# Longer lag between the u and v halves of the PEER gather pipeline, with the gate weighing, the tile add and the gather issue moved to slot positions

A Trainium2 kernel in raw Bass, reviewed for correctness before it was run.

## The reference

~~~python
import jax, jax.numpy as jnp
from jax import lax
import numpy as np
D_MODEL = 1024
BATCH = 1
SEQ = 256
DEPTH = 2
GRID_W = 64
CTX_LEN = 256
HEAD_DIM = 64
ROPE_BASE = 10000.0
NORM_EPS = 1e-6
GN_EPS = 1e-5
NEG_INF = -1e30
NA_HEADS = D_MODEL // HEAD_DIM // 2
NA_ROWS = 8
NA_COLS = 16
RET_HEADS = D_MODEL // HEAD_DIM // 2
RET_CHUNK = 128
W_A = NA_HEADS * HEAD_DIM
W_B = RET_HEADS * HEAD_DIM
AB_SPLITS = (W_A, 2 * W_A, 3 * W_A, 3 * W_A + W_B, 3 * W_A + 2 * W_B, 3 * W_A + 3 * W_B)
AB_IN = 3 * W_A + 4 * W_B
AB_OUT = W_A + W_B
SWA_Q_HEADS = D_MODEL // HEAD_DIM
SWA_KV_HEADS = 4
SWA_WINDOW = 128
SWA_Q_W = SWA_Q_HEADS * HEAD_DIM
SWA_KV_W = SWA_KV_HEADS * HEAD_DIM
SWA_IN = SWA_Q_W + 2 * SWA_KV_W
SWA_OUT = SWA_Q_W
PEER_HEADS = 8
PEER_KEYS = 128
PEER_EXPERTS = PEER_KEYS * PEER_KEYS
PEER_TOPK = 16
PEER_QDIM = 256
PEER_BLOCK = 128
kernel_name = 'hybrid_na_retention_swa_peer'
def rms_norm(x, g):
    xf = x.astype(jnp.float32)
    y = xf * lax.rsqrt(jnp.mean(xf * xf, axis=-1, keepdims=True) + NORM_EPS)
    return (y * g.astype(jnp.float32)).astype(x.dtype)
def modulate(x, gain, shift, scale):
    return rms_norm(x, gain) * (1.0 + scale) + shift
def adaln(cond, w, b):
    return jnp.split(jax.nn.silu(cond) @ w + b, 6, axis=-1)
def axial_rope(n_tokens, head_dim):
    t = jnp.arange(n_tokens)
    row = (t // GRID_W).astype(jnp.float32)
    col = (t % GRID_W).astype(jnp.float32)
    n_freq = head_dim // 4
    inv_freq = jnp.power(ROPE_BASE, -jnp.arange(n_freq, dtype=jnp.float32) / n_freq)
    ang = jnp.concatenate([row[:, None] * inv_freq, col[:, None] * inv_freq], axis=-1)
    return jnp.cos(ang), jnp.sin(ang)
def apply_rope(x, cos, sin):
    half = x.shape[-1] // 2
    x1, x2 = x[..., :half], x[..., half:]
    c = cos[None, :, None, :].astype(x.dtype)
    s = sin[None, :, None, :].astype(x.dtype)
    return jnp.concatenate([x1 * c - x2 * s, x1 * s + x2 * c], axis=-1)
def context_attention(q, k, v, sink=None):
    B, L, Hq, d = q.shape
    Hkv = k.shape[2]
    G = Hq // Hkv
    s = jnp.einsum('bqkgd,blkd->bkgql', q.reshape(B, L, Hkv, G, d), k).astype(jnp.float32)
    if sink is not None:
        sink_col = jnp.broadcast_to(sink.reshape(Hkv, G, 1, 1).astype(jnp.float32), (B, Hkv, G, L, 1))
        s = jnp.concatenate([s, sink_col], axis=-1)
    p = jax.nn.softmax(s, axis=-1)[..., :L].astype(v.dtype)
    return jnp.einsum('bkgql,blkd->bqkgd', p, v).reshape(B, L, Hq, d)
def neighbourhood_attention(q, k, v, k_ctx, v_ctx, rpb):
    B, S, H, d = q.shape
    rows = S // GRID_W
    kr = min(NA_ROWS, rows)
    n_keys = kr * NA_COLS
    r = jnp.arange(rows)
    col = jnp.arange(GRID_W)
    key_rows = jnp.clip(r - kr // 2, 0, rows - kr)[:, None] + jnp.arange(kr)
    key_cols = jnp.clip(col - NA_COLS // 2, 0, GRID_W - NA_COLS)[:, None] + jnp.arange(NA_COLS)
    key_tok = (key_rows[:, None, :, None] * GRID_W + key_cols[None, :, None, :]).reshape(rows, GRID_W, n_keys)
    dr = key_rows - r[:, None] + (NA_ROWS - 1)
    dc = key_cols - col[:, None] + (NA_COLS - 1)
    bias = rpb[:, dr[:, None, :, None], dc[None, :, None, :]]
    bias = bias.reshape(H, rows, GRID_W, n_keys).transpose(1, 0, 2, 3)
    q_rows = q.reshape(B, rows, GRID_W, H, d).transpose(1, 0, 2, 3, 4)
    def one_row(args):
        q_r, tok_r, bias_r = args
        k_w = k[:, tok_r]
        v_w = v[:, tok_r]
        s_loc = jnp.einsum('bwhd,bwkhd->bhwk', q_r, k_w).astype(jnp.float32) + bias_r.astype(jnp.float32)
        s_ctx = jnp.einsum('bwhd,blhd->bhwl', q_r, k_ctx).astype(jnp.float32)
        p = jax.nn.softmax(jnp.concatenate([s_loc, s_ctx], axis=-1), axis=-1).astype(v.dtype)
        return (jnp.einsum('bhwk,bwkhd->bwhd', p[..., :n_keys], v_w)
                + jnp.einsum('bhwl,blhd->bwhd', p[..., n_keys:], v_ctx))
    out = lax.map(one_row, (q_rows, key_tok, bias))
    return out.transpose(1, 0, 2, 3, 4).reshape(B, S, H, d)
def retention_scan(q, k, v, log_gamma, state0):
    B, T, H, dk = q.shape
    dv = v.shape[-1]
    C = RET_CHUNK
    n = T // C
    to_chunks = lambda t: t.reshape(B, n, C, H, t.shape[-1]).transpose(1, 0, 3, 2, 4)
    i = jnp.arange(C, dtype=jnp.float32)
    diff = i[:, None] - i[None, :]
    lg = log_gamma[:, None, None]
    decay_intra = jnp.where(diff >= 0, jnp.exp(lg * jnp.maximum(diff, 0.0)), 0.0)
    decay_q = jnp.exp(log_gamma[:, None] * (i + 1.0))[None, :, :, None]
    decay_k = jnp.exp(log_gamma[:, None] * (C - 1.0 - i))[None, :, :, None]
    decay_chunk = jnp.exp(log_gamma * C)[None, :, None, None]
    def step(S, xs):
        qb, kb, vb = xs
        intra = jnp.einsum('bhid,bhjd->bhij', qb, kb) * decay_intra
        o = jnp.einsum('bhij,bhjv->bhiv', intra, vb) + jnp.einsum('bhid,bhdv->bhiv', qb * decay_q, S)
        S = S * decay_chunk + jnp.einsum('bhjd,bhjv->bhdv', kb * decay_k, vb)
        return S, o
    S_T, o = lax.scan(step, state0, (to_chunks(q), to_chunks(k), to_chunks(v)))
    return o.transpose(1, 0, 3, 2, 4).reshape(B, T, H, dv), S_T
def bidirectional_retention(q, k, v, log_gamma, state_fwd0, state_bwd0):
    o_f, s_f = retention_scan(q, k, v, log_gamma[0], state_fwd0)
    o_b, s_b = retention_scan(q[:, ::-1], k[:, ::-1], v[:, ::-1], log_gamma[1], state_bwd0)
    diag = jnp.einsum('bthd,bthd->bth', q, k).astype(jnp.float32)[..., None] * v.astype(jnp.float32)
    return o_f + o_b[:, ::-1] - diag, s_f, s_b
def retention_output(o, g):
    mu = jnp.mean(o, axis=-1, keepdims=True)
    oc = o - mu
    on = oc * lax.rsqrt(jnp.mean(oc * oc, axis=-1, keepdims=True) + GN_EPS)
    B, T = o.shape[0], o.shape[1]
    return (on.reshape(B, T, -1) * jax.nn.silu(g.astype(jnp.float32))).astype(g.dtype)
def mixer_na_retention(hx, hc, w_in, w_out, q_norm, k_norm, rpb, ret_log_decay, cos, sin, need_ctx):
    B, S, _ = hx.shape
    L = hc.shape[1]
    scale = HEAD_DIM ** -0.5
    def split(p, T):
        aq, ak, av, bq, bk, bv, bg = jnp.split(p, AB_SPLITS, axis=-1)
        heads = lambda t: t.reshape(B, T, -1, HEAD_DIM)
        return heads(aq), heads(ak), heads(av), heads(bq), heads(bk), heads(bv), bg
    aqx, akx, avx, bqx, bkx, bvx, bgx = split(hx @ w_in, S)
    aqc, akc, avc, bqc, bkc, bvc, bgc = split(hc @ w_in, L)
    aqx = rms_norm(aqx, q_norm) * scale
    akx = rms_norm(akx, k_norm)
    aqc = rms_norm(aqc, q_norm) * scale
    akc = rms_norm(akc, k_norm)
    oa_x = neighbourhood_attention(aqx, akx, avx, akc, avc, rpb)
    log_gamma = -jnp.exp(ret_log_decay.astype(jnp.float32))
    zeros = jnp.zeros((B, RET_HEADS, HEAD_DIM, HEAD_DIM), jnp.float32)
    ob_c, st_f, st_b = bidirectional_retention(bqc * scale, bkc, bvc, log_gamma, zeros, zeros)
    ob_x, _, _ = bidirectional_retention(apply_rope(bqx, cos, sin) * scale, apply_rope(bkx, cos, sin),
                                         bvx, log_gamma, st_f, st_b)
    yx = jnp.concatenate([oa_x.reshape(B, S, -1), retention_output(ob_x, bgx)], axis=-1) @ w_out
    if not need_ctx:
        return yx, None
    oa_c = context_attention(aqc, akc, avc)
    yc = jnp.concatenate([oa_c.reshape(B, L, -1), retention_output(ob_c, bgc)], axis=-1) @ w_out
    return yx, yc
def windowed_gqa(q, k, v, k_ctx, v_ctx, sink):
    B, S, Hq, d = q.shape
    Hkv = k.shape[2]
    G = Hq // Hkv
    L = k_ctx.shape[1]
    blk = SWA_WINDOW
    n = S // blk
    n_loc = 3 * blk
    def key_blocks(t):
        tp = jnp.pad(t, ((0, 0), (blk, blk), (0, 0), (0, 0))).reshape(B, n + 2, blk, Hkv, d)
        tb = jnp.concatenate([tp[:, :-2], tp[:, 1:-1], tp[:, 2:]], axis=2)
        return tb.transpose(1, 0, 2, 3, 4)
    kb, vb = key_blocks(k), key_blocks(v)
    qb = q.reshape(B, n, blk, Hkv, G, d).transpose(1, 0, 2, 3, 4, 5)
    i = jnp.arange(n)
    q_pos = i[:, None] * blk + jnp.arange(blk)[None, :]
    key_pos = i[:, None] * blk - blk + jnp.arange(n_loc)[None, :]
    mask = ((jnp.abs(q_pos[:, :, None] - key_pos[:, None, :]) <= SWA_WINDOW)
            & (key_pos[:, None, :] >= 0) & (key_pos[:, None, :] < S))
    sink_col = jnp.broadcast_to(sink.reshape(Hkv, G, 1, 1).astype(jnp.float32), (B, Hkv, G, blk, 1))
    def one_block(args):
        q_i, k_i, v_i, m_i = args
        s_loc = jnp.where(m_i, jnp.einsum('bqkgd,bskd->bkgqs', q_i, k_i).astype(jnp.float32), NEG_INF)
        s_ctx = jnp.einsum('bqkgd,blkd->bkgql', q_i, k_ctx).astype(jnp.float32)
        p = jax.nn.softmax(jnp.concatenate([s_loc, s_ctx, sink_col], axis=-1), axis=-1).astype(v.dtype)
        return (jnp.einsum('bkgqs,bskd->bqkgd', p[..., :n_loc], v_i)
                + jnp.einsum('bkgql,blkd->bqkgd', p[..., n_loc:n_loc + L], v_ctx))
    out = lax.map(one_block, (qb, kb, vb, mask))
    return out.transpose(1, 0, 2, 3, 4, 5).reshape(B, S, Hq, d)
def mixer_window_gqa(hx, hc, w_in, w_out, q_norm, k_norm, sink, cos, sin, need_ctx):
    B, S, _ = hx.shape
    L = hc.shape[1]
    scale = HEAD_DIM ** -0.5
    def split(p, T):
        q, k, v = jnp.split(p, (SWA_Q_W, SWA_Q_W + SWA_KV_W), axis=-1)
        return (q.reshape(B, T, SWA_Q_HEADS, HEAD_DIM), k.reshape(B, T, SWA_KV_HEADS, HEAD_DIM),
                v.reshape(B, T, SWA_KV_HEADS, HEAD_DIM))
    qx, kx, vx = split(hx @ w_in, S)
    qc, kc, vc = split(hc @ w_in, L)
    qx = apply_rope(rms_norm(qx, q_norm), cos, sin) * scale
    kx = apply_rope(rms_norm(kx, k_norm), cos, sin)
    qc = rms_norm(qc, q_norm) * scale
    kc = rms_norm(kc, k_norm)
    yx = windowed_gqa(qx, kx, vx, kc, vc, sink).reshape(B, S, -1) @ w_out
    if not need_ctx:
        return yx, None
    yc = context_attention(qc, kc, vc, sink).reshape(B, L, -1) @ w_out
    return yx, yc
def peer(h, w_q, sub_keys, u, v):
    B, T, D = h.shape
    q = (h @ w_q).reshape(B, T, PEER_HEADS, 2, PEER_QDIM // 2)
    s = jnp.einsum('bthpd,hpnd->bthpn', q, sub_keys).astype(jnp.float32)
    s1, i1 = lax.top_k(s[..., 0, :], PEER_TOPK)
    s2, i2 = lax.top_k(s[..., 1, :], PEER_TOPK)
    cand_s = (s1[..., :, None] + s2[..., None, :]).reshape(B, T, PEER_HEADS, PEER_TOPK * PEER_TOPK)
    cand_i = (i1[..., :, None] * PEER_KEYS + i2[..., None, :]).reshape(B, T, PEER_HEADS, PEER_TOPK * PEER_TOPK)
    top_s, pos = lax.top_k(cand_s, PEER_TOPK)
    idx = jnp.take_along_axis(cand_i, pos, axis=-1)
    gate = jax.nn.softmax(top_s, axis=-1)
    n_e = PEER_HEADS * PEER_TOPK
    nb = (B * T) // PEER_BLOCK
    hb = h.reshape(nb, PEER_BLOCK, D)
    ib = idx.reshape(nb, PEER_BLOCK, n_e)
    gb = gate.reshape(nb, PEER_BLOCK, n_e)
    def one_block(args):
        h_i, i_i, g_i = args
        act = jax.nn.gelu(jnp.einsum('td,ted->te', h_i, u[i_i]), approximate=False)
        return jnp.einsum('te,ted->td', (g_i * act).astype(h.dtype), v[i_i])
    return lax.map(one_block, (hb, ib, gb)).reshape(B, T, D)
def setup_inputs(seed: int = 0) -> dict:
    key = jax.random.key(seed)
    ks = jax.random.split(key, 24)
    f32 = jnp.float32
    n_even = (DEPTH + 1) // 2
    n_odd = DEPTH // 2
    nrm = lambda k, shape, s: jax.random.normal(k, shape, f32) * s
    base_decay = jnp.log(-jnp.log1p(-jnp.power(2.0, -5.0 - jnp.arange(RET_HEADS, dtype=f32))))
    return {
        'x': nrm(ks[0], (BATCH, SEQ, D_MODEL), 1.0),
        'c': nrm(ks[1], (BATCH, D_MODEL), 1.0),
        'ctx': nrm(ks[2], (BATCH, CTX_LEN, D_MODEL), 1.0),
        'c_ctx': nrm(ks[3], (D_MODEL,), 1.0),
        'mod_w': nrm(ks[4], (DEPTH, D_MODEL, 6 * D_MODEL), D_MODEL ** -0.5),
        'mod_b': nrm(ks[5], (DEPTH, 6 * D_MODEL), 0.02),
        'norm1_g': 1.0 + nrm(ks[6], (DEPTH, D_MODEL), 0.02),
        'norm2_g': 1.0 + nrm(ks[7], (DEPTH, D_MODEL), 0.02),
        'ab_w_in': nrm(ks[8], (n_even, D_MODEL, AB_IN), D_MODEL ** -0.5),
        'ab_w_out': nrm(ks[9], (n_even, AB_OUT, D_MODEL), AB_OUT ** -0.5),
        'na_q_norm': 1.0 + nrm(ks[10], (n_even, HEAD_DIM), 0.02),
        'na_k_norm': 1.0 + nrm(ks[11], (n_even, HEAD_DIM), 0.02),
        'na_rpb': nrm(ks[12], (n_even, NA_HEADS, 2 * NA_ROWS - 1, 2 * NA_COLS - 1), 0.1),
        'ret_log_decay': base_decay[None, None, :] + nrm(ks[13], (n_even, 2, RET_HEADS), 0.05),
        'swa_w_in': nrm(ks[14], (n_odd, D_MODEL, SWA_IN), D_MODEL ** -0.5),
        'swa_w_out': nrm(ks[15], (n_odd, SWA_OUT, D_MODEL), SWA_OUT ** -0.5),
        'swa_q_norm': 1.0 + nrm(ks[16], (n_odd, HEAD_DIM), 0.02),
        'swa_k_norm': 1.0 + nrm(ks[17], (n_odd, HEAD_DIM), 0.02),
        'swa_sink': nrm(ks[18], (n_odd, SWA_Q_HEADS), 0.5),
        'peer_w_q': nrm(ks[19], (DEPTH, D_MODEL, PEER_HEADS * PEER_QDIM), D_MODEL ** -0.5),
        'peer_sub_keys': nrm(ks[20], (DEPTH, PEER_HEADS, 2, PEER_KEYS, PEER_QDIM // 2), (PEER_QDIM // 2) ** -0.5),
        'peer_u': nrm(ks[21], (DEPTH, PEER_EXPERTS, D_MODEL), D_MODEL ** -0.5),
        'peer_v': nrm(ks[22], (DEPTH, PEER_EXPERTS, D_MODEL), 0.5),
    }
def reference(x, c, ctx, c_ctx, mod_w, mod_b, norm1_g, norm2_g, ab_w_in, ab_w_out, na_q_norm, na_k_norm,
              na_rpb, ret_log_decay, swa_w_in, swa_w_out, swa_q_norm, swa_k_norm, swa_sink,
              peer_w_q, peer_sub_keys, peer_u, peer_v):
    S = x.shape[1]
    cos, sin = axial_rope(S, HEAD_DIM)
    x_lat, x_ctx = x, ctx
    for l in range(DEPTH):
        need_ctx = l < DEPTH - 1
        sh1, sc1, g1, sh2, sc2, g2 = [m[:, None, :] for m in adaln(c, mod_w[l], mod_b[l])]
        ch1, cs1, cg1, ch2, cs2, cg2 = adaln(c_ctx, mod_w[l], mod_b[l])
        hx = modulate(x_lat, norm1_g[l], sh1, sc1)
        hc = modulate(x_ctx, norm1_g[l], ch1, cs1)
        j = l // 2
        if l % 2 == 0:
            yx, yc = mixer_na_retention(hx, hc, ab_w_in[j], ab_w_out[j], na_q_norm[j], na_k_norm[j],
                                        na_rpb[j], ret_log_decay[j], cos, sin, need_ctx)
        else:
            yx, yc = mixer_window_gqa(hx, hc, swa_w_in[j], swa_w_out[j], swa_q_norm[j], swa_k_norm[j],
                                      swa_sink[j], cos, sin, need_ctx)
        x_lat = x_lat + g1 * yx
        hx2 = modulate(x_lat, norm2_g[l], sh2, sc2)
        x_lat = x_lat + g2 * peer(hx2, peer_w_q[l], peer_sub_keys[l], peer_u[l], peer_v[l])
        if need_ctx:
            x_ctx = x_ctx + cg1 * yc
            hc2 = modulate(x_ctx, norm2_g[l], ch2, cs2)
            x_ctx = x_ctx + cg2 * peer(hc2, peer_w_q[l], peer_sub_keys[l], peer_u[l], peer_v[l])
    return x_lat
_drawn_inputs = setup_inputs
def setup_inputs(seed=0):
    import zlib
    import numpy as np
    out = dict(_drawn_inputs(seed))
    spreads = {}
    factors = {'na_q_norm': 5.492,
     'na_k_norm': 4.765,
     'na_rpb': 3.386,
     'swa_q_norm': 8.0,
     'swa_k_norm': 8.0,
     'swa_sink': 8.0}
    for name, (base, spread) in spreads.items():
        noise = np.random.default_rng([zlib.crc32(name.encode()), seed]).standard_normal(out[name].shape)
        drawn = base * np.exp(spread * noise) if base else spread * noise
        out[name] = __import__('jax').numpy.asarray(drawn.astype(out[name].dtype))
    for name, factor in factors.items():
        out[name] = (out[name] * factor).astype(out[name].dtype)
    return out
~~~

## The kernel before

This version passed the check below.

Parts that the change does not touch are left out, as marked.

~~~python
from contextlib import ExitStack
import numpy as np
import concourse.bass as bass
from concourse import mybir
ALU = mybir.AluOpType
ACT = mybir.ActivationFunctionType
AX = mybir.AxisListType.X
F32 = mybir.dt.float32
U32 = mybir.dt.uint32
P = 128
D = 1024
KC = D // P
TOK = 256
NT = 2 * TOK // P
HD = 64
GRID_W = 64
NA_ROWS, NA_COLS = 8, 16
WINDOW = 128
NEG = -1e30
LOWEST = -3.4e38
HEADS0 = 8
HEADS1, KV1 = 16, 4
BLK = 512
NW = 3
PH = 8
TOPK = 16
NU = 8
NV = 4
NR = 4
T_ID = 0
T_ROPE = T_ID + P
T_DIST = T_ROPE + 2 * 96
T_MASK = T_DIST + 2 * TOK
T_IOTA = T_MASK + 2 * TOK
T_END = T_IOTA + TOPK
def constant_table():
    t = np.zeros((P, T_END), np.float32)
    t[:, T_ID:T_ID + P] = np.eye(P)
    tok = np.arange(TOK)
    nf = HD // 4
    inv = np.power(10000.0, -np.arange(nf) / nf)
    ang = np.concatenate([(tok // GRID_W)[:, None] * inv, (tok % GRID_W)[:, None] * inv], axis=1)
    rope = np.concatenate([np.cos(ang), -np.sin(ang), np.sin(ang)], axis=1)
    t[:, T_ROPE:T_DIST] = rope.reshape(2, P, 96).transpose(1, 0, 2).reshape(P, 192)
    i, j = np.arange(TOK)[None, :], np.arange(TOK)[:, None]
    t[:, T_DIST:T_MASK] = (i - j).reshape(2, P, TOK).transpose(1, 0, 2).reshape(P, 2 * TOK)
    out = np.abs(i - j) > WINDOW
    t[:, T_MASK:T_IOTA] = np.where(out, NEG, 0.0).reshape(2, P, TOK).transpose(1, 0, 2).reshape(P, 2 * TOK)
    t[:, T_IOTA:] = np.arange(TOPK)
    return t
def bias_places():
    rows = TOK // GRID_W
    kr = min(NA_ROWS, rows)
    t = np.arange(TOK)
    r, c = t // GRID_W, t % GRID_W
    r0 = np.clip(r - kr // 2, 0, rows - kr)
    c0 = np.clip(c - NA_COLS // 2, 0, GRID_W - NA_COLS)
    dr = r[None, :] - r[:, None] + NA_ROWS - 1
    dc = c[None, :] - c[:, None] + NA_COLS - 1
    inside = ((r[None] >= r0[:, None]) & (r[None] < r0[:, None] + kr)
              & (c[None] >= c0[:, None]) & (c[None] < c0[:, None] + NA_COLS))
    return dr, np.where(inside, dc, 2 * NA_COLS - 1)
def spread(costs, first, last):
    total, at, out = sum(costs), 0.0, []
    for c in costs:
        out.append(first + int(at / total * (last - first)))
        at += c
    return out
def backbone(nc, a, out):
    with ExitStack() as ctx:
        def sb(name, shape, dt=F32):
            return ctx.enter_context(nc.sbuf_tensor(name, shape, dt))
        def sem(name):
            return ctx.enter_context(nc.semaphore(name))
        PASS = [(0, [2, 3]), (0, [0, 1]), (1, [0]), (1, [1])]
        NORM = [(0, [2, 3]), (0, [0, 1]), (1, [2, 3]), (1, [0]), (1, [1])]
        KIND0 = ["q", "k", "v", "rq", "rk", "rv", "gate"]
        UNITS, U_OF = [], []
# ... lines 79 to 87 left out
        NORMED, TURNED = ("q", "k", "kv"), ("q", "k", "kv", "rq", "rk")
        normed = [sum(u[3] in NORMED for u in UNITS[:n]) for n in range(len(UNITS) + 1)]
        turned = [sum(u[3] in TURNED for u in UNITS[:n]) for n in range(len(UNITS) + 1)]
        ITEMS, I_OF = [], []
# ... lines 92 to 95 left out
        XN_OF = np.cumsum([0] + [len(tl) for _, tl in NORM]).tolist()
        T_OF = np.cumsum([0] + [len(tl) for _, tl in PASS]).tolist()
        TILE = [(l, t) for l, tl in PASS for t in tl]
        RET = [0, HEADS0, 3 * HEADS0]
        RMS = {k: n for n, k in enumerate([("n1", 0), ("n2", 0), ("n1", 1), ("n2", 1), ("n1", 2), ("n1", 3),
                                           ("n1", 4), ("n2", 2), ("n2", 3)])}
        ROW = {k: n for n, k in enumerate([(p, w) for p in range(4) for w in ("g1", "g2", "A2", "sh2")
                                           if (p, w) != (3, "g2")])}
        VEC = {"g1": 2, "sh2": 3, "A2": 4, "g2": 5}
        X = sb("resid", [P, NT, D])
        W = sb("wring", [P, NW, 2048])
        G2 = sb("g2_rows", [P, 2, D])
        TB = sb("table", [P, T_END])
        VC = sb("vec_cols", [P, P])
        MC = [sb(f"mod_cols{l}", [P, 48, 2]) for l in range(2)]
        SC = sb("silu_c", [P, 2, KC])
        gains = sb("gains", [P, 4, HD])
        LG = sb("log_gamma", [P, 4, 16])
# ... lines 114 to 118 left out
        TOPV = sb("top_vals", [P, 3, 16, TOPK])
        TOPI = sb("top_idx", [P, 3, 16, TOPK], U32)
        spare = sb("spare", [P, 2, P])
        IDX = sb("idx", [P, NR, TOPK], U32)
        BEST = sb("best", [P, NR, TOPK])
        EXPS = sb("exps", [P, NR, TOPK])
        EZ = sb("exp_sum", [P, 3, NR])
        ri = sb("route_idx", [P, 3, TOPK], U32)
        rf = sb("route_idx_f", [P, 4, TOPK])
        rc = sb("route_cand", [P, 2, TOPK * TOPK])
        av_ = sb("act_w", [P, 3, 2, TOPK])
        diag = sb("diag", [P, NV, P])
        TMP = sb("tmp", [P, 512])
        UB = sb("u_rows", [P, NU, D])
        VB = sb("v_rows", [P, NV, D])
        H2 = sb("h2", [P, 3, D])
        AR = sb("arena", [P, 18432])
        PS = ctx.enter_context(nc.psum_tensor("ps", [P, 8, 512], F32))
# ... lines 137 to 139 left out
        QA = view(0, 2048, "p (w c n) -> p w c n", w=2, c=4)
        KA = view(2048, 4096, "p (w c n) -> p w c n", w=2, c=4)
        VA = view(6144, 4096, "p (w t n) -> p w t n", w=2, t=NT)
        SK = view(0, 2048, "p (h n) -> p h n", h=16)
# ... lines 144 to 146 left out
        O = view(10240, 2048, "p (t n) -> p t n", t=2)
        XN = O
        HT = view(12288, 2048, "p (k n) -> p k n", k=KC)
        M0 = 14336
        SQ = view(M0, 1024, "p (b n) -> p b n", b=2)
        QN = view(M0 + 1024, 1024, "p (b n) -> p b n", b=2)
        T1, T2 = AR[:, M0 + 2048:M0 + 2560], AR[:, M0 + 2560:M0 + 3072]
        PB = view(M0, 1024, "p (b n) -> p b n", b=2)
        PT = view(M0 + 1024, 1024, "p (b k n) -> p b k n", b=2, k=4)
        NB = view(M0 + 3072, 1024, "p (b t n) -> p b t n", b=2, t=2)
        ST = view(M0, 2048, "p (b w n) -> p b w n", b=2, w=2)
        DC = view(M0 + 2048, 1024, "p (w n) -> p w n", w=2)
        DT = view(M0 + 3072, 1024, "p (w n) -> p w n", w=2)
        OC = view(M0, 1024, "p (t n) -> p t n", t=2)
        G1 = AR[:, M0:M0 + 1024]
        YT = view(M0 + 1024, 1024, "p (b n) -> p b n", b=2)
        ROWS2 = view(M0 + 2048, 2048, "p (w n) -> p w n", w=2)
        MR = AR[0:2, M0 + 2048:M0 + 3072].rearrange("p (b n) -> p b n", b=2)
        QTB = view(M0, 512, "p (b n) -> p b n", b=2)
# ... lines 166 to 182 left out
        pq_mm, pq_ev, ps_mm, tp_done = sem("pq_mm"), sem("pq_ev"), sem("ps_mm"), sem("tp_done")
        routed, exps_done = sem("routed"), sem("exps_done")
        u_in = [sem(f"u_in{i}") for i in range(NU)]
        v_in = [sem(f"v_in{i}") for i in range(NV)]
        u_dot, act_done, w_ready = sem("u_dot"), sem("gelu_done"), sem("w_ready")
        dg_ready, v_used, tile_added, st_out = sem("diag_ready"), sem("v_used"), sem("tile_added"), sem("st_out")
        blocks = []
        def group(kind, l, n, b, split, freed):
# ... lines 191 to 236 left out
        def table_of(*parts):
# ... lines 238 to 241 left out
            return out
        S1 = TOPK * 8
        c1 = c_norm(1) + c_proj(1) + c_attn(1) + c_ret(1) + c_out(1) + c_prep(1)
        c3 = c_attn(3) + c_out(3) + c_prep(3)
        WINDOWS = [(0, 4), (4, 6)]
        READY = [3 + 1 + 2 * len(tl) + 5 for _, tl in PASS]
        BESIDE = {0: table_of((c_prep(0)[READY[0]:], 1, 19), (c1, 19, 14 * TOPK + 8),
                              ([3.4] * 24 + [1.0], 2 * S1, 3 * S1), (c_norm(2) + c_proj(2), 3 * S1, 3 * S1 + 24),
                              (c_norm(3) + c_proj(3), 3 * S1 + 26, 4 * S1 - 10)),
                  4: table_of((c_prep(2)[READY[2]:], 4 * S1 + 1, 4 * S1 + 13), (c3, 4 * S1 + 13, 4 * S1 + 6 * TOPK + 8))}
        def chain(*steps):
            for s in steps:
                yield from s
        def ready(p, steps):
            for _ in range(READY[p]):
                next(steps)
            return steps
        def steps_at(T0, slot, steps):
            for _ in range(BESIDE[T0].get(slot, 0)):
                next(steps)
        block = ctx.enter_context(nc.Block())
        @block.sync
        def _(sp):
            sp.dma_start(TB[:, :], a["table"]).then_inc(ld_tab, 16)
            sm = W[:, 2, :]
            sp.dma_start(sm[0:96, 0:P], a["mod_b"].rearrange("l (j p) -> (l j) p", p=P)).then_inc(ld_row, 16)
            sp.dma_start(sm[96:112, 0:P], a["norm1_g"].rearrange("l (j p) -> (l j) p", p=P)).then_inc(ld_row, 16)
            sp.dma_start(sm[112:128, 0:P], a["norm2_g"].rearrange("l (j p) -> (l j) p", p=P)).then_inc(ld_row, 16)
            sp.dma_start(sm[0:8, P:2 * P], a["c"].rearrange("b (j p) -> (b j) p", p=P)).then_inc(ld_row, 16)
            sp.dma_start(sm[8:16, P:2 * P], a["c_ctx"].rearrange("(j p) -> j p", p=P)).then_inc(ld_row, 16)
            src = {"mod": lambda l: a["mod_w"][l], "in": lambda l: (a["ab_w_in"], a["swa_w_in"])[l][0],
                   "out": lambda l: (a["ab_w_out"], a["swa_w_out"])[l][0], "wq": lambda l: a["peer_w_q"][l]}
            for n, (_, kind, l, b, split, half, _) in enumerate(blocks):
                if n == 2:
                    sp.wait_ge(setup_t, 2)
                if n >= NW:
                    sp.wait_ge(*blocks[n - NW][6])
                w = src[kind](l)
                if split == "K":
                    w = w[half * 512:(half + 1) * 512, b * BLK:(b + 1) * BLK]
                else:
                    w = w[:, b * BLK + half * 256:b * BLK + (half + 1) * 256]
                cols = 512 if split == "K" else 256
                sp.dma_start(W[:, n % NW, :].rearrange("p (k n) -> p k n", n=cols),
                             w.rearrange("(k p) n -> p k n", p=P)).then_inc(w_in[n % NW], 16)
            sp.wait_ge(tile_added, len(TILE))
            sp.dma_start(out.rearrange("b (t p) d -> p (b t) d", p=P), X[:, 0:2, :]).then_inc(st_out, 16)
            sp.wait_ge(st_out, 16)
        @block.gpsimd
        def _(pool):
            def gather(table, g, j, ring, nring, landed):
                nc.gpsimd.indirect_dma_start(
                    out=ring[:, j % nring, :], out_offset=None, in_=table,
                    in_offset=bass.IndirectOffsetOnAxis(ap=IDX[:, g % NR, j:j + 1], axis=0))\
                    .then_inc(landed[j % nring], 16)
            for T0, T1_ in WINDOWS:
                l = TILE[T0][0]
                for g in range(8 * T0, 8 * T1_ + 1):
                    if g < 8 * T1_:
                        pool.wait_ge(routed, g + 1)
                    for j in range(TOPK):
                        if g < 8 * T1_:
                            if TOPK * g + j >= NU:
                                pool.wait_ge(u_dot, TOPK * g + j - NU + 1)
                            gather(a[f"peer_u{l}"], g, j, UB, NU, u_in)
                        if g > 8 * T0:
                            if TOPK * (g - 1) + j >= NV:
                                pool.wait_ge(v_used, TOPK * (g - 1) + j - NV + 1)
                            gather(a[f"peer_v{l}"], g - 1, j, VB, NV, v_in)
        @block.tensor
        def _(pe):
            def turn(dst, src, n=P):
                return nc.tensor.transpose(dst, src, ident[0:n, 0:n])
            def ada(l):
                for b in range(12):
                    for half in range(2):
                        w = w_wait(pe, ("mod", l, b, half)).rearrange("p (k n) -> p k n", n=256)
                        for k in range(KC):
                            mm = nc.tensor.matmul(PS[0:2, b % 2, half * 256:(half + 1) * 256], SC[:, :, k], w[:, k, :],
                                                  start=k == 0, stop=k == KC - 1)
                        mm.then_inc(mod_mm, 1)
                        if half == 0 and b >= 1:
                            mod_turn(l, b - 1)
                        yield
                mod_turn(l, 11)
                yield
            def mod_turn(l, b):
                if l == 1 and b == 0:
                    pe.wait_ge(row_ev, ROW[1, "sh2"] + 1)
                pe.wait_ge(mod_row, 12 * l + b + 1)
                for jj in range(4):
                    j = 4 * b + jj
                    mm = turn(PS[:, 5, 2 * j:2 * j + 2], MR[:, b % 2, jj * P:(jj + 1) * P], 2)
                mm.then_inc(mod_tr, 1)
            def row(p, which):
                l, tl = PASS[p]
                c, v, n = tl[0] // 2, VEC[which], ROW[p, which]
                pe.wait_ge(mc_done, l + 1)
                if n:
                    pe.wait_ge(row_ev, n)
                for k in range(KC):
                    mm = nc.tensor.matmul(PS[:, 4 + k // 4, (k % 4) * P:(k % 4 + 1) * P],
                                          MC[l][:, v * KC + k, c:c + 1].broadcast_to([P, P]), ident, start=True, stop=True)
                mm.then_inc(row_mm, 1)
            def norm1(j):
                yield
                tl = NORM[j][1]
                nt = len(tl)
                pe.wait_ge(n1_xn, XN_OF[j + 1])
                pe.wait_ge(*[(mc_done, 1), (tp_done, 16), (tp_done, 32), (pr_ev, turned[U_OF[2][1]]),
# ... lines 352 to 362 left out
            def proj(j):
# ... lines 364 to 368 left out
                for u in range(u0, u1 + 2):
# ... lines 370 to 379 left out
                    m = u - 2
                    if m >= u0 and UNITS[m][3] in TURNED:
                        n = turned[m]
                        pe.wait_ge(pr_qn, n + 1)
# ... lines 384 to 499 left out
                l, tl = PASS[p]
                nt, t0 = len(tl), T_OF[p]
                for which in ("g2", "A2", "sh2"):
                    if (p, which) in ROW:
                        row(p, which)
                    yield
                yield
                pe.wait_ge(op_x, 2 * (t0 + nt))
                for n in range(2 * nt):
                    t, q = t0 + n // 2, n % 2
                    pe.wait_ge(n2_h, t + 1)
                    if n >= 2:
                        pe.wait_ge(n2_ev, 2 * t0 + n - 1)
                    for c in range(4):
                        mm = turn(PS[:, 2 + n % 2, c * P:(c + 1) * P], H2[:, t % 3, (4 * q + c) * P:(4 * q + c + 1) * P])
                    mm.then_inc(n2_tr, 1)
                    yield
                pe.wait_ge(n2_ev, 2 * (t0 + nt))
                pe.wait_ge(sk_in, 16 * min(p + 1, 3))
                lo = (tl[0] % 2) * P
                for hp in range(17):
                    if hp < 16:
                        n = 16 * p + hp
                        w = w_wait(pe, ("wq", p, hp // 4, hp % 4 // 2)).rearrange("p (k n) -> p k n", n=256)
                        if hp >= 2:
                            pe.wait_ge(pq_ev, n - 1)
                        for k in range(KC):
                            mm = nc.tensor.matmul(PS[:, hp % 2, 0:nt * P], w[:, k, (hp % 2) * P:(hp % 2 + 1) * P],
                                                  HT[:, k, lo:lo + nt * P], start=k == 0, stop=k == KC - 1)
                        mm.then_inc(pq_mm, 1)
                    if hp >= 1:
                        m = hp - 1
                        pe.wait_ge(pq_ev, 16 * p + m + 1)
                        if m >= 2:
                            pe.wait_ge(tp_done, 16 * p + m - 1)
                        for e in range(nt):
                            mm = nc.tensor.matmul(PS[:, 2 + m % 2, e * P:(e + 1) * P], QTB[:, m % 2, e * P:(e + 1) * P],
                                                  SK[:, m, :], start=True, stop=True)
                        mm.then_inc(ps_mm, 1)
                    yield
            def gathers(T0, T1_, steps):
                for slot in range(S1 * T0, S1 * T1_ + TOPK):
                    steps_at(T0, slot, steps)
                    s = slot - TOPK
                    if s < S1 * T0:
                        continue
                    if s % S1 == 0 and s:
                        pe.wait_ge(tile_added, s // S1)
                    j = s % TOPK
                    pe.wait_ge(v_in[j % NV], 16 * (s // NV + 1))
                    pe.wait_ge(dg_ready, s + 1)
                    for e in range(2):
                        mm = nc.tensor.matmul(PS[:, 6 + e, :], diag[:, j % NV, :], VB[:, j % NV, e * 512:(e + 1) * 512],
                                              start=s % S1 == 0, stop=s % S1 == S1 - 1, skip_group_check=True)
                    mm.then_inc(v_used, 1)
                assert next(steps, "end") == "end"
            pe.wait_ge(ld_tab, 16)
            pe.wait_ge(ld_row, 80)
            turn(PS[:, 6, 0:P], W[:, 2, 0:P]).then_inc(setup_t, 1)
            turn(PS[:, 7, 0:16], W[0:16, 2, P:2 * P], 16).then_inc(setup_t, 1)
            pe.wait_ge(setup_sc, 1)
            for _ in chain(ada(0), norm1(0), proj(0), attn(0), ret(0), outp(0)):
                pass
            rest = ready(0, prep(0))
            gathers(0, 4, chain(rest, norm1(1), proj(1), attn(1), ret(1), outp(1), prep(1),
                                ada(1), norm1(2), proj(2), norm1(3), proj(3)))
            for _ in chain(norm1(4), proj(4), attn(2), outp(2)):
                pass
            rest = ready(2, prep(2))
            gathers(4, 6, chain(rest, attn(3), outp(3), prep(3)))
        @block.scalar
        def _(act):
            def load_bias(h):
                act.dma_start(NB[:, h % 2, :, :], a["nab"][h].rearrange("(t p) n -> p t n", p=P)).then_inc(nb_in[h % 2], 16)
            def root(which, n, tl):
                act.wait_ge(n_ms, RMS[which, n] + 1)
                lo, hi = tl[0], tl[-1] + 1
                nc.scalar.activation(st[:, 2, lo:hi], st[:, 1, lo:hi], ACT.Sqrt).then_inc(n_rt, 1)
            def ada(l):
                for n in range(25):
                    b = n // 2
                    if n % 2:
                        act.wait_ge(mod_mm, 24 * l + n + 1)
                        if b >= 2:
                            act.wait_ge(mod_tr, 12 * l + b - 1)
# ... lines 585 to 595 left out
            def proj(j):
                u0, u1 = U_OF[j]
                for u in range(u0, u1 + 2):
                    if u < u1 and UNITS[u][3] in NORMED:
                        n = normed[u]
                        wd = 256 if UNITS[u][3] == "kv" else 512
                        act.wait_ge(pr_mm, u + 1)
                        if n >= 2:
                            act.wait_ge(pr_ms, n - 1)
                        if UNITS[u][0] == 1 and turned[u] >= 2:
                            act.wait_ge(pr_qn, turned[u] - 1)
                        nc.scalar.activation(SQ[:, n % 2, 0:wd], PS[:, (0, 1, 4)[u % 3], 0:wd], ACT.Square).then_inc(pr_sq, 1)
                    m = u - 1
                    if u0 <= m < u1 and UNITS[m][3] in NORMED:
                        n = normed[m]
                        act.wait_ge(pr_ms, n + 1)
                        nc.scalar.activation(nst[:, n % 2, 1, :], nst[:, n % 2, 0, :], ACT.Sqrt).then_inc(pr_rt, 1)
                    m = u - 2
                    if m >= u0 and UNITS[m][3] in TURNED:
                        l, g, t, kind = UNITS[m]
                        n = turned[m]
# ... lines 617 to 626 left out
            def attn(p):
# ... lines 628 to 638 left out
                for i in range(i0, i1 + 2):
                    if i < i1:
# ... lines 641 to 643 left out
                        if i - 2 >= i0:
                            act.wait_ge(at_tr, i - 1)
                        if p == 1 and t == 0 and 1 <= h < HEADS0 - 1:
                            load_bias(h + 1)
                        if l == 1:
# ... lines 649 to 673 left out
            def outp(p):
                l, tl = PASS[p]
                nt, t0 = len(tl), T_OF[p]
                yield
                for n in range(2 * nt):
                    t, q = tl[n // 2], n % 2
                    act.wait_ge(op_tr, 2 * t0 + n + 1)
                    if n == 0 and p < 3:
                        act.dma_start(SK, a["subk"][l]).then_inc(sk_in, 16)
                    nc.scalar.activation(HT[:, 4 * q:4 * q + 4, (t % 2) * P:(t % 2 + 1) * P],
                                         PS[:, 2 + n % 2, :].rearrange("p (c n) -> p c n", c=4), ACT.Copy).then_inc(op_ev, 1)
                    yield
                for u in range(2 * nt):
                    yield
            def prep(p):
                l, tl = PASS[p]
                nt, t0 = len(tl), T_OF[p]
                for _ in range(3):
                    yield
                root("n2", p, tl)
                yield
                for n in range(2 * nt):
                    t, q = tl[n // 2], n % 2
                    act.wait_ge(n2_tr, 2 * t0 + n + 1)
                    nc.scalar.activation(HT[:, 4 * q:4 * q + 4, (t % 2) * P:(t % 2 + 1) * P],
                                         PS[:, 2 + n % 2, :].rearrange("p (c n) -> p c n", c=4), ACT.Copy).then_inc(n2_ev, 1)
                    yield
                for hp in range(17):
                    if hp < 16:
                        act.wait_ge(pq_mm, 16 * p + hp + 1)
                        if hp >= 2:
                            act.wait_ge(ps_mm, 16 * p + hp - 1)
                        nc.scalar.activation(QTB[:, hp % 2, 0:nt * P], PS[:, hp % 2, 0:nt * P], ACT.Copy).then_inc(pq_ev, 1)
                    yield
            def exps(g):
                act.wait_ge(routed, g + 1)
                if g >= NR:
                    act.wait_ge(w_ready, g - NR + 1)
                nc.scalar.activation(EXPS[:, g % NR, :], BEST[:, g % NR, :], ACT.Exp, bias=EZ[:, 0, g % NR:g % NR + 1],
                                     accum_out=EZ[:, 1, g % NR:g % NR + 1]).then_inc(exps_done, 1)
            def gathers(T0, T1_, steps):
                exps(8 * T0)
                exps(8 * T0 + 1)
                for slot in range(S1 * T0, S1 * T1_ + TOPK):
                    s = slot - TOPK
                    g, j = divmod(s, TOPK)
                    if s >= S1 * T0 and j == 0:
                        act.wait_ge(u_dot, s + TOPK)
                        nc.scalar.activation(av_[:, 1, g % 2, :], av_[:, 0, g % 2, :], ACT.Gelu).then_inc(act_done, 1)
                    steps_at(T0, slot, steps)
                    if s < S1 * T0:
                        continue
                    if j == 0:
                        act.wait_ge(w_ready, g + 1)
                    if s >= NV:
                        act.wait_ge(v_used, s - NV + 1)
                    nc.scalar.activation(diag[:, j % NV, :], ident, ACT.Copy, scale=av_[:, 2, g % 2, j:j + 1]).then_inc(dg_ready, 1)
                    if j == TOPK - 1 and g + 2 < 8 * T1_:
                        exps(g + 2)
                assert next(steps, "end") == "end"
            act.dma_start(X[:, 0:2, :], a["x"].rearrange("b (t p) d -> p (b t) d", p=P)).then_inc(ld_x, 16)
            act.dma_start(X[:, 2:4, :], a["ctx"].rearrange("b (t p) d -> p (b t) d", p=P)).then_inc(ld_x, 16)
            for n, name in enumerate(["na_q_norm", "na_k_norm", "swa_q_norm", "swa_k_norm"]):
                act.dma_start(gains[:, n, :], a[name].broadcast_to([P, HD])).then_inc(ld_g, 16)
            act.dma_start(LG[:, 3, :], a["ret_log_decay"].rearrange("a b c -> a (b c)").broadcast_to([P, 16])).then_inc(ld_g, 16)
            act.dma_start(sink[:, 0, :], a["swa_sink"].broadcast_to([P, HEADS1])).then_inc(ld_g, 16)
            act.wait_ge(setup_t, 2)
            nc.scalar.activation(SC[:, :, :], PS[:, 7, 0:16].rearrange("p (c k) -> p c k", c=2), ACT.Silu).then_inc(setup_sc, 1)
            act.wait_ge(ld_g, 96)
            nc.scalar.activation(LG[:, 0, :], LG[:, 3, :], ACT.Exp).then_inc(lg_e, 1)
            act.wait_ge(ld_x, 32)
            for _ in chain(ada(0), norm1(0), proj(0), attn(0), ret(0), outp(0)):
                pass
            rest = ready(0, prep(0))
            gathers(0, 4, chain(rest, norm1(1), proj(1), attn(1), ret(1), outp(1), prep(1),
                                ada(1), norm1(2), proj(2), norm1(3), proj(3)))
            for _ in chain(norm1(4), proj(4), attn(2), outp(2)):
                pass
            rest = ready(2, prep(2))
            gathers(4, 6, chain(rest, attn(3), outp(3), prep(3)))
        @block.vector
        def _(v):
            count = [0]
            def link(ins):
                count[0] += 1
                ins.then_inc(dv, 1)
                v.wait_ge(dv, count[0])
            def rms(which, n, tl, junk):
                for t in tl:
                    ins = nc.vector.tensor_tensor_reduce(junk(t), X[:, t, :], X[:, t, :], 1.0, 0.0, ALU.mult, ALU.add,
# ... lines 764 to 884 left out
            def proj(j):
                u0, u1 = U_OF[j]
                for u in range(u0, u1 + 2):
                    if u < u1 and UNITS[u][3] in NORMED:
                        part_a(u)
                    if u0 <= u - 1 < u1:
# ... lines 891 to 988 left out
            def prep(p):
# ... lines 990 to 1001 left out
                if t0 + nt > 3:
                    v.wait_ge(u_dot, S1 * (t0 + nt - 3))
                rms("n2", p, tl, lambda t: H2[:, (t0 + tl.index(t)) % 3, :])
                for e, t in enumerate(tl):
# ... lines 1006 to 1034 left out
            def route(g):
# ... lines 1036 to 1038 left out
                if g >= 1:
                    v.wait_ge(routed, g)
                if g >= NR:
                    v.wait_ge(exps_done, g - NR + 1)
                    v.wait_ge(v_used, TOPK * (g - NR + 1))
                nc.vector.tensor_copy(rf[:, 0:2, :], idx)
                cand = rc[:, 0, :].rearrange("p (i j) -> p i j", j=TOPK)
# ... lines 1046 to 1049 left out
                nc.vector.max_index(ri[:, 0, 0:8], best[:, 0:8], rc[:, 0, :])
                link(nc.vector.match_replace(rc[:, 1, :], best[:, 0:8], rc[:, 0, :], LOWEST))
                link(nc.vector.max(best[:, 8:16], rc[:, 1, :]))
                link(nc.vector.max_index(ri[:, 0, 8:16], best[:, 8:16], rc[:, 1, :]))
                nc.vector.tensor_single_scalar(ri[:, 1, :], ri[:, 0, :], 4, ALU.logical_shift_right)
                link(nc.vector.tensor_single_scalar(ri[:, 2, :], ri[:, 0, :], TOPK - 1, ALU.bitwise_and))
                link(nc.vector.tensor_copy(rf[:, 2:4, :], ri[:, 1:3, :]))
                for p in range(2):
                    oh = rc[:, p, :].rearrange("p (s k) -> p s k", k=TOPK)
                    ins = nc.vector.tensor_tensor(oh, rf[:, 2 + p, :].unsqueeze(2).broadcast_to([P, TOPK, TOPK]),
                                                  TB[:, T_IOTA:T_END].unsqueeze(1).broadcast_to([P, TOPK, TOPK]), ALU.is_equal)
                link(ins)
                for p in range(2):
                    oh = rc[:, p, :].rearrange("p (s k) -> p s k", k=TOPK)
                    ins = nc.vector.tensor_tensor(oh, oh, rf[:, p, :].unsqueeze(1).broadcast_to([P, TOPK, TOPK]), ALU.mult)
                link(ins)
                link(nc.vector.tensor_reduce(rf[:, 2:4, :], rc[:, :, :].rearrange("p b (s k) -> p b s k", k=TOPK), AX, ALU.add))
                nc.vector.scalar_tensor_tensor(out=IDX[:, g % NR, :], in0=rf[:, 2, :], scalar=float(P), in1=rf[:, 3, :],
                                               op0=ALU.mult, op1=ALU.add).then_inc(routed, 1)
            def weigh(g):
                v.wait_ge(exps_done, g + 1)
                link(nc.vector.reciprocal(EZ[:, 2, g % NR:g % NR + 1], EZ[:, 1, g % NR:g % NR + 1]))
                v.wait_ge(act_done, g + 1)
                if g >= 2:
                    v.wait_ge(dg_ready, TOPK * (g - 1))
                nc.vector.scalar_tensor_tensor(out=av_[:, 2, g % 2, :], in0=av_[:, 1, g % 2, :], scalar=EZ[:, 2, g % NR:g % NR + 1],
                                               in1=EXPS[:, g % NR, :], op0=ALU.mult, op1=ALU.mult).then_inc(w_ready, 1)
            def add_tile(T):
                t = TILE[T][1]
                v.wait_ge(v_used, S1 * (T + 1))
                for e in range(2):
                    cols = slice(e * 512, (e + 1) * 512)
                    link(nc.vector.tensor_tensor(TMP[:, :], PS[:, 6 + e, :], G2[:, (0, 0, 1, 1, 0, 0)[T], cols], ALU.mult))
                    ins = nc.vector.tensor_tensor(X[:, t, cols], X[:, t, cols], TMP[:, :], ALU.add)
                    if e == 0:
                        link(ins)
                ins.then_inc(tile_added, 1)
                v.wait_ge(tile_added, T + 1)
            def gathers(T0, T1_, steps):
                route(8 * T0)
                route(8 * T0 + 1)
                for slot in range(S1 * T0, S1 * T1_ + TOPK):
                    steps_at(T0, slot, steps)
                    if slot >= S1 * T1_:
                        continue
                    g, j = divmod(slot, TOPK)
                    v.wait_ge(u_in[j % NU], 16 * (slot // NU + 1))
                    if j == 0 and g >= 2:
                        v.wait_ge(act_done, g - 1)
                    nc.vector.tensor_tensor_reduce(UB[:, j % NU, :], UB[:, j % NU, :], H2[:, g // 8 % 3, :], 1.0, 0.0,
                                                   ALU.mult, ALU.add, av_[:, 0, g % 2, j:j + 1]).then_inc(u_dot, 1)
                    if j == TOPK - 1:
                        weigh(g)
                        if g % 8 == 0 and g > 8 * T0:
                            add_tile(g // 8 - 1)
                        if g + 2 < 8 * T1_:
                            route(g + 2)
                assert next(steps, "end") == "end"
                add_tile(T1_ - 1)
            v.wait_ge(setup_t, 1)
            link(nc.vector.tensor_copy(VC[:, :], PS[:, 6, 0:P]))
            v.wait_ge(lg_e, 1)
            link(nc.vector.tensor_scalar(LG[:, 1, :], LG[:, 0, :], 1.0, None, ALU.mult))
            link(nc.vector.tensor_scalar(LG[:, 2, :], LG[:, 0, :], -float(TOK), None, ALU.mult))
            link(nc.vector.tensor_scalar(LG[:, 0, :], LG[:, 0, :], -1.0, None, ALU.mult))
            nc.vector.tensor_scalar(sink[:, 1, :], sink[:, 0, :], -1.0, None, ALU.mult).then_inc(lg_done, 1)
            v.wait_ge(ld_x, 32)
            v.wait_ge(ld_g, 96)
            n0 = norm1(0)
            next(n0)
            mod_cols(0)
            for _ in chain(n0, proj(0), attn(0), ret(0), outp(0)):
                pass
            rest = ready(0, prep(0))
            gathers(0, 4, chain(rest, norm1(1), proj(1), attn(1), ret(1), outp(1), prep(1),
                                ada(1), norm1(2), proj(2), norm1(3), proj(3)))
            for _ in chain(norm1(4), proj(4), attn(2), outp(2)):
                pass
            rest = ready(2, prep(2))
            gathers(4, 6, chain(rest, attn(3), outp(3), prep(3)))
_INS = ["x", "c", "ctx", "c_ctx", "mod_w", "mod_b", "norm1_g", "norm2_g", "ab_w_in", "ab_w_out", "na_q_norm",
        "na_k_norm", "ret_log_decay", "swa_w_in", "swa_w_out", "swa_q_norm", "swa_k_norm", "swa_sink",
        "peer_w_q"]
def kernel(**inputs):
    import concourse.bacc as _bacc
    from concourse.bass_utils import run_bass_kernel_spmd as _run
    nc = _bacc.Bacc("TRN2", target_bir_lowering=False, num_devices=1)
    laid = {name: np.asarray(inputs[name]) for name in _INS}
    laid["table"] = constant_table()
    rpb = np.asarray(inputs["na_rpb"])[0]
    dr, dc = bias_places()
    padded = np.concatenate([rpb, np.full(rpb.shape[:2] + (1,), NEG, rpb.dtype)], axis=2)
    laid["nab"] = padded[:, dr, dc]
    sk = np.asarray(inputs["peer_sub_keys"])
    laid["subk"] = np.ascontiguousarray(sk.transpose(0, 4, 1, 2, 3)).reshape(2, P, 16, P)
    for l in range(2):
        laid[f"peer_u{l}"] = np.asarray(inputs["peer_u"])[l]
        laid[f"peer_v{l}"] = np.asarray(inputs["peer_v"])[l]
    arrays, aps = {}, {}
    for name, arr in laid.items():
        arr = np.ascontiguousarray(arr)
        arrays[f"in_{name}"] = arr
        aps[name] = nc.dram_tensor(f"in_{name}", arr.shape, mybir.dt.from_np(arr.dtype), kind="ExternalInput").ap()
    out = nc.dram_tensor("out_0", (1, TOK, D), F32, kind="ExternalOutput").ap()
# ... lines 1154 to 1157 left out
~~~

## The change

The change separates the v half of the expert pipeline from the u half by `LAG = TOPK + 4` slots instead of exactly one group. The GELU and the gate weighing of a group then have a few slots to finish before the first diagonal needs them. Pool issues both gather streams from one slot loop, and TensorE and ScalarE shift their v work by the same lag. VectorE weighs a group one dot product after that group ends and adds a finished tile at slot `LAG` of the next tile, so it waits less on ScalarE and TensorE.

~~~diff
--- before.py
+++ after.py
@@ -26,8 +26,9 @@
 TOPK = 16
 NU = 8
 NV = 4
 NR = 4
+LAG = TOPK + 4
 T_ID = 0
 T_ROPE = T_ID + P
 T_DIST = T_ROPE + 2 * 96
 T_MASK = T_DIST + 2 * TOK
@@ -295,20 +296,20 @@
                     in_offset=bass.IndirectOffsetOnAxis(ap=IDX[:, g % NR, j:j + 1], axis=0))\
                     .then_inc(landed[j % nring], 16)
             for T0, T1_ in WINDOWS:
                 l = TILE[T0][0]
-                for g in range(8 * T0, 8 * T1_ + 1):
-                    if g < 8 * T1_:
-                        pool.wait_ge(routed, g + 1)
-                    for j in range(TOPK):
-                        if g < 8 * T1_:
-                            if TOPK * g + j >= NU:
-                                pool.wait_ge(u_dot, TOPK * g + j - NU + 1)
-                            gather(a[f"peer_u{l}"], g, j, UB, NU, u_in)
-                        if g > 8 * T0:
-                            if TOPK * (g - 1) + j >= NV:
-                                pool.wait_ge(v_used, TOPK * (g - 1) + j - NV + 1)
-                            gather(a[f"peer_v{l}"], g - 1, j, VB, NV, v_in)
+                for slot in range(S1 * T0, S1 * T1_ + LAG):
+                    if slot < S1 * T1_:
+                        if slot % TOPK == 0:
+                            pool.wait_ge(routed, slot // TOPK + 1)
+                        if slot >= NU:
+                            pool.wait_ge(u_dot, slot - NU + 1)
+                        gather(a[f"peer_u{l}"], slot // TOPK, slot % TOPK, UB, NU, u_in)
+                    s = slot - LAG
+                    if s >= S1 * T0:
+                        if s >= NV:
+                            pool.wait_ge(v_used, s - NV + 1)
+                        gather(a[f"peer_v{l}"], s // TOPK, s % TOPK, VB, NV, v_in)
         @block.tensor
         def _(pe):
             def turn(dst, src, n=P):
                 return nc.tensor.transpose(dst, src, ident[0:n, 0:n])
@@ -537,11 +538,11 @@
                                                   SK[:, m, :], start=True, stop=True)
                         mm.then_inc(ps_mm, 1)
                     yield
             def gathers(T0, T1_, steps):
-                for slot in range(S1 * T0, S1 * T1_ + TOPK):
+                for slot in range(S1 * T0, S1 * T1_ + LAG):
                     steps_at(T0, slot, steps)
-                    s = slot - TOPK
+                    s = slot - LAG
                     if s < S1 * T0:
                         continue
                     if s % S1 == 0 and s:
                         pe.wait_ge(tile_added, s // S1)
@@ -713,14 +714,15 @@
                                      accum_out=EZ[:, 1, g % NR:g % NR + 1]).then_inc(exps_done, 1)
             def gathers(T0, T1_, steps):
                 exps(8 * T0)
                 exps(8 * T0 + 1)
-                for slot in range(S1 * T0, S1 * T1_ + TOPK):
-                    s = slot - TOPK
+                for slot in range(S1 * T0, S1 * T1_ + LAG):
+                    s = slot - LAG
+                    if slot % TOPK == 0 and S1 * T0 < slot <= S1 * T1_:
+                        g = slot // TOPK - 1
+                        act.wait_ge(u_dot, slot)
+                        nc.scalar.activation(av_[:, 1, g % 2, :], av_[:, 0, g % 2, :], ACT.Gelu).then_inc(act_done, 1)
                     g, j = divmod(s, TOPK)
-                    if s >= S1 * T0 and j == 0:
-                        act.wait_ge(u_dot, s + TOPK)
-                        nc.scalar.activation(av_[:, 1, g % 2, :], av_[:, 0, g % 2, :], ACT.Gelu).then_inc(act_done, 1)
                     steps_at(T0, slot, steps)
                     if s < S1 * T0:
                         continue
                     if j == 0:
@@ -1087,10 +1089,14 @@
                 v.wait_ge(tile_added, T + 1)
             def gathers(T0, T1_, steps):
                 route(8 * T0)
                 route(8 * T0 + 1)
-                for slot in range(S1 * T0, S1 * T1_ + TOPK):
+                for slot in range(S1 * T0, S1 * T1_ + LAG):
                     steps_at(T0, slot, steps)
+                    if slot % TOPK == 1 and S1 * T0 < slot:
+                        weigh(slot // TOPK - 1)
+                    if slot % S1 == LAG and slot - S1 >= S1 * T0 and slot < S1 * T1_:
+                        add_tile(slot // S1 - 1)
                     if slot >= S1 * T1_:
                         continue
                     g, j = divmod(slot, TOPK)
                     v.wait_ge(u_in[j % NU], 16 * (slot // NU + 1))
@@ -1098,11 +1104,8 @@
                         v.wait_ge(act_done, g - 1)
                     nc.vector.tensor_tensor_reduce(UB[:, j % NU, :], UB[:, j % NU, :], H2[:, g // 8 % 3, :], 1.0, 0.0,
                                                    ALU.mult, ALU.add, av_[:, 0, g % 2, j:j + 1]).then_inc(u_dot, 1)
                     if j == TOPK - 1:
-                        weigh(g)
-                        if g % 8 == 0 and g > 8 * T0:
-                            add_tile(g // 8 - 1)
                         if g + 2 < 8 * T1_:
                             route(g + 2)
                 assert next(steps, "end") == "end"
                 add_tile(T1_ - 1)
~~~

## The check

The check is the build for the chip, then a run in the instruction-level simulator with its race detector on. The run must end, and the outputs must be finite and agree with the reference within bounds. The ways it can end:

A. it passes
B. a data race: two accesses to the same memory (SBUF, PSUM or DRAM) that nothing orders, a PSUM bank conflict among them
C. a semaphore race: a wait that different increments can meet, or an increment or clear that is not ordered with a wait and can change what the wait sees
D. deadlock or hang: instructions wait on each other for ever, whether the build finds the cycle, the simulator stops, or the run times out
E. NaN or inf turns up in an output or on the way
F. wrong values: finite, but they differ from the reference by more than the check allows
G. a read of memory that was never written or still holds another tile's data, or an access out of bounds
H. the build refuses the kernel: no space, an operand or instruction that the hardware rules do not allow, or a check of the builder such as low-precision accumulation
I. the chip stops the program with an error

## The review, before the run

**Least trusted: the guard on `weigh`.** VectorE now runs `if slot % TOPK == 1 and S1 * T0 < slot: weigh(slot // TOPK - 1)`. The first group to weigh is `8 * T0`, at slot `S1 * T0 + 17`. The guard already admits `S1 * T0 + 1`.

For `T0 = 0`, slot 1 gives `1 % 16 == 1` and `0 < 1`, so `weigh(-1)` runs:
- `v.wait_ge(exps_done, 0)` and `v.wait_ge(act_done, 0)` pass at once, and `g >= 2` is false.
- `-1 % NR` is 3, so the reciprocal reads `EZ[:, 1, 3:4]`. ScalarE has at most run `exps(0)` and `exps(1)`, which fill columns 0 and 1. `exps(3)` comes only after the diagonals of group 1.
- `-1 % 2` is 1, so the product reads `av_[:, 1, 1, :]`, which the GELU of group 1 first writes after `u_dot` reaches 32. It also reads `EXPS[:, 3, :]`, equally unwritten.
- These are separate `sb` tensors, and no shown line initialises them. Unwritten bytes are NaN in the simulator, so the reciprocal gives NaN and `av_[:, 2, 1, :]` gets NaN.
- The call still does `.then_inc(w_ready, 1)`.

**Semaphore count after that.** `w_ready` runs one ahead. ScalarE's `act.wait_ge(w_ready, g + 1)` for group 0, at slot 20, is met by the spurious increment. For group 1, at slot 36, the wait for 2 is met by `weigh(-1)` and `weigh(0)`, and the first `diag` may then read `av_[:, 2, 1, 0:1]` while `weigh(1)` is still to write it at VectorE slot 33. No other wait orders `weigh(1)` and that read, so this is a data race behind the NaN.

In window `T0 = 4`, slot 513 calls `weigh(31)` a second time. It was already called at slot 513 of the first window's tail, so `w_ready` is then two ahead.

The GELU guard on ScalarE is correct: `slot % TOPK == 0 and S1 * T0 < slot` first fires at `S1 * T0 + 16`, giving group `8 * T0`.

**Checked and found safe**
- `IDX` ring: `route(g + 2)` at slot 16g+15 needs `v_used >= 16(g-1)`. TensorE reaches that count at slot 16g+3, so four slots of `NR` still suffice.
- Pool: the v gather at slot s+20 first passes `u_dot >= s+13`, which VectorE has already produced. `v_used >= s - NV + 1` guards `VB`, and `u_dot` guards `UB`.
- `add_tile(T)` at slot 128(T+1)+20 waits for `v_used = 128(T+1)`. The last such matmul is at TensorE slot 128(T+1)+19. TensorE runs its steps for the next slot before waiting on `tile_added`, so there is no cycle.
- Banks 6 and 7: the next tile's first matmul waits on `tile_added`, so the drain and the overwrite are ordered.
- `add_tile(2)` falls at slot 404, before `norm1(3)` starts at 410. `add_tile(1)` at 276 precedes `norm1(2)` at 384.
- `av_[:, 0]` reuse: `act_done >= g - 1` still precedes the dots of group g. For true groups, `dg_ready >= 16(g-1)` still guards `av_[:, 2]`.
- Tails: all loops end at `S1 * T1_ + LAG`. The last weigh is at `S1 * T1_ + 1`, and `add_tile(T1_ - 1)` follows the loop.
- Shapes and dtypes are unchanged, and a wait for 0 is harmless.

**Which failure comes first.** The NaN is produced at slot 1, long before the unordered `diag` read at slot 36. If NaN stops the run where it appears, that is the first failure. If only outputs are tested for it, the race detector should report `av_` first. The root is a read of never-written memory, so that label is also possible.

Chances: A 2%, B 25%, C 2%, D 3%, E 45%, F 2%, G 19%, H 1%, I 1%.

Forecast: E

## The result

The version read memory that it had not written, or went out of bounds.

~~~text
RuntimeError: Attempt to read data for sbuf tensor exp_sum (id: 27) accessed memory that's uninitialized
~~~

## The repair

A later version passed the same check. Against the failing version:

~~~diff
--- before.py
+++ after.py
@@ -1086,19 +1086,19 @@
                     if e == 0:
                         link(ins)
                 ins.then_inc(tile_added, 1)
                 v.wait_ge(tile_added, T + 1)
             def gathers(T0, T1_, steps):
                 route(8 * T0)
                 route(8 * T0 + 1)
                 for slot in range(S1 * T0, S1 * T1_ + LAG):
                     steps_at(T0, slot, steps)
-                    if slot % TOPK == 1 and S1 * T0 < slot:
+                    if slot % TOPK == 1 and S1 * T0 + TOPK < slot <= S1 * T1_ + 1:
                         weigh(slot // TOPK - 1)
                     if slot % S1 == LAG and slot - S1 >= S1 * T0 and slot < S1 * T1_:
                         add_tile(slot // S1 - 1)
                     if slot >= S1 * T1_:
                         continue
                     g, j = divmod(slot, TOPK)
                     v.wait_ge(u_in[j % NU], 16 * (slot // NU + 1))
                     if j == 0 and g >= 2:
                         v.wait_ge(act_done, g - 1)
~~~

## Why

**The fault.** The new line `if slot % TOPK == 1 and S1 * T0 < slot:` admits slots that close no group of the window, and it runs `weigh(slot // TOPK - 1)` on them. Group g ends at slot 16g + 15, so under this modulo test the first legal weigh of a window is at slot `S1 * T0 + 17`. The guard already holds at `S1 * T0 + 1`.

**How the message arises.** In `gathers(0, 4, ...)` VectorE runs `route(0)`, `route(1)` and the dot product of slot 0. At slot 1 it calls `weigh(1 // 16 - 1)`, which is `weigh(-1)`.

The call starts with `v.wait_ge(exps_done, g + 1)`, a wait for 0, which passes. The reciprocal then reads `EZ[:, 1, g % NR:g % NR + 1]`. In Python `-1 % 4` is 3, so it reads column 3.

`EZ` is the tensor `exp_sum`. Row 1 gets its value from `accum_out` in `exps(g)`, at column `g % NR`, and column 3 is first written by `exps(3)`. ScalarE issues `exps(0)` and `exps(1)` ahead of its loop. It issues `exps(3)` at s = 31, which is slot 51, and only after `act.wait_ge(w_ready, 2)` for group 1. Column 3 is therefore unwritten at VectorE's slot 1. The simulator refuses the read: "sbuf tensor exp_sum (id: 27) accessed memory that's uninitialized".

**What else the guard let in (not run).**
- The increment of `weigh(-1)` puts `w_ready` one ahead. The diagonals of a group could then start before its weights are written.
- The loop runs to `S1 * T1_ + LAG`, so the first window covers slots up to 531. Slot 529 gives `529 % 16 == 1` and calls `weigh(32)`. VectorE waits there for `exps_done` to reach 33. The 33rd increment comes from `exps(32)`, which opens ScalarE's `gathers(4, 6, ...)` and itself waits for `routed` to reach 33. That increment comes from `route(32)`, which opens VectorE's `gathers(4, 6, ...)`, later in VectorE's program than slot 529. Neither engine could go on.
- The second window would weigh group 31 again at slot 513, and ask for group 48, which does not exist, at slot 785.

**The repair.** One line changes: `S1 * T0 + TOPK < slot <= S1 * T1_ + 1`. The lower bound removes slots 1 and 513 at the start of the two windows, so `weigh(-1)` and the second `weigh(31)` vanish. The upper bound removes slots 529 and 785 at the ends.

What remains is slots 17 to 513 for groups 0 to 31, and 529 to 769 for groups 32 to 47, one call for each group. That restores `w_ready` to the count of weighed groups. It is a cure; nothing was zeroed to hide the read.

The rest of the change stands unaltered in the passing version: `LAG`, Pool's slot loop, the moved GELU and the moved `add_tile`. The old code needed no such guard, because it called `weigh(g)` at `j == TOPK - 1`, after the `continue` for slots past the window.

**Not settled.** The message names the tensor and not the instruction. The bias row of `EZ` is written in lines left out, but the repair touches only the weigh guard. No run shows the hang or the `w_ready` race.

## On a chip

Yes, by the code's own counts, though not run on a chip: at slot 529 of the first window VectorE would wait for an `exps_done` increment that depends on its own later `route(32)`, and the Trainium skill's "Debugging Trainium Hangs" lists unsatisfiable semaphore waits as a cause of hangs. The early `w_ready` increment could also let diagonals take weights not yet written. Nothing shown says a chip would refuse the unwritten read itself.

## The review in hindsight

The review named the cause and chose another letter. It traced slot 1 to `weigh(-1)`, column 3 of `EZ` and the missing `exps(3)`, which is the read that the tool refused. It then forecast E on "If NaN stops the run where it appears, that is the first failure". That assumed the simulator would hand the unwritten bytes to the reciprocal as NaN. The run shows the read itself being refused. The review's own remark, "The root is a read of never-written memory, so that label is also possible", pointed to G, but it ranked third.

The review also missed half of the fault. Its tail check says "The last weigh is at `S1 * T1_ + 1`". It did not list the slots in the tail: the loop runs to slot 531, and 529 is also 1 modulo 16, so `weigh(32)` would be called there. The new range end and the missing upper bound show this, and so does the ScalarE guard `S1 * T0 < slot <= S1 * T1_`, which has one. The further claim that `w_ready` is "two ahead" in the second window therefore describes a place that this version could not reach.

## What to carry to other kernels

When work tied to the end of a group is moved to a later slot, recompute the first and the last slot at which it may run, and list every slot that the new test admits at both ends of every window. A lag longer than one group can add a second match of a modulo test in the tail. An index of -1 passes a wait for g + 1 at once and wraps under `%` to the last ring column, which nothing may have filled yet. In this run such a read was reported as uninitialised memory, with no NaN reported first.
